# A change to a kernel

A Trainium2 kernel in raw Bass. Each change is traced through the code before it is run; then its result is given, and at the end why.

## The inputs

From the reference program:

~~~python
D_MODEL = 2048
BATCH = 1
SEQ = 256
DEPTH = 1
CHUNK = 64
D_MIX = D_MODEL
D_LRU = D_MIX // 2
D_POOL = D_MIX - D_LRU
LRU_HEADS = 16
LRU_HEAD_DIM = D_LRU // LRU_HEADS
CONV_WIDTH = 4
LRU_C = 8.0
POOL_WINDOWS = (2, 4, 8, 16)
POOL_GROUPS = len(POOL_WINDOWS)
POOL_GROUP_DIM = D_POOL // POOL_GROUPS
D_FF = ((8 * D_MODEL + 3 * 256 - 1) // (3 * 256)) * 256
N_MOD = 6
EPS = 1e-6
N_HEADS_MLA = 8
Q_LORA_RANK = 512
KV_LORA_RANK = 512
QK_NOPE_DIM = 128
QK_ROPE_DIM = 64
QK_HEAD_DIM = QK_NOPE_DIM + QK_ROPE_DIM
V_HEAD_DIM = 128
MLA_WIDTH = N_HEADS_MLA * V_HEAD_DIM
N_HEADS_SB = 8
SB_HEAD_DIM = 128
SB_WIDTH = N_HEADS_SB * SB_HEAD_DIM
D_FF_2 = -(-8 * D_MODEL // (3 * 256)) * 256
D_IN = Q_LORA_RANK + KV_LORA_RANK + QK_ROPE_DIM + 3 * SB_WIDTH + 2 * D_MODEL
Q_BLOCK = 128
ROPE_THETA = 10000.0
_drawn_inputs = setup_inputs
def setup_inputs(seed=0):
    out = dict(first_inputs(seed))
    for name, value in second_inputs(seed + 1).items():
        if name != "x":
            out[name + "_2"] = value
    return out
def setup_inputs(seed=0):
    import zlib
    import numpy as np
    out = dict(_drawn_inputs(seed))
    spreads = {}
    factors = {'g_norm_mix': 3.612,
     'b_conv': 4.468,
     'b_rg_a': 8.0,
     'b_rg_i': 8.0,
     'ls_pool': 2.705,
     'g_norm_ffn': 3.661,
     'g_norm1_2': 7.178,
     'g_norm2_2': 4.204,
     'g_q_latent_2': 8.0,
     'g_kv_latent_2': 8.0,
     'g_q_head_2': 8.0,
     'g_k_head_2': 8.0}
    for name, (base, spread) in spreads.items():
        noise = np.random.default_rng([zlib.crc32(name.encode()), seed]).standard_normal(out[name].shape)
        drawn = base * np.exp(spread * noise) if base else spread * noise
        out[name] = __import__('jax').numpy.asarray(drawn.astype(out[name].dtype))
    for name, factor in factors.items():
        out[name] = (out[name] * factor).astype(out[name].dtype)
    return out
~~~

## The kernel

This version passes the check below. Parts that the changes do not touch are left out, as marked.

~~~python
import numpy as np
from contextlib import ExitStack
import concourse.bass as bass
from concourse import mybir
F32 = mybir.dt.float32
F32R = mybir.dt.float32r
I32 = mybir.dt.int32
ALU = mybir.AluOpType
ACT = mybir.ActivationFunctionType
AX_X = mybir.AxisListType.X
T = 256
D = 2048
P = 128
KT = D // P
# ... lines 15 to 30 left out
BLOCKS = -(-_at // P)
PERM, TRI, EVEN, ODD, SB_ONE, SB_NEG, MLA_NEG, FREQ, SIGN, N_CONST = 0, 128, 256, 384, 512, 896, 1280, 1664, 1665, 1792
IDENT, ONES, INV, N_BASE = 0, 128, 256, 320
# ... lines 34 to 38 left out
LAT = [("A", 8), ("B", 12), ("C", 16), ("A", 0), ("B", 4), ("A", 20), ("B", 24)]
# ... lines 40 to 62 left out
class Count:
    def __init__(self):
        self.at, self.start, self.per, self.turn = 0, 0, 0, None
    def enter(self, turn, per):
        self.start, self.per, self.turn = self.at, per, turn
    def leave(self, turns):
        assert self.at - self.start == self.per, (self.at - self.start, self.per)
        self.at, self.per = self.start + self.per * turns, 0
    def value(self, more=0, times=1, over=1):
        n = (self.at + more) // over * times
        if not self.per:
            return n
        assert self.per % over == 0
        return self.turn * (self.per // over * times) + n
class Counts:
    def __init__(self):
        self.unit, self.sub = Count(), Count()
        self.A, self.B, self.C = Count(), Count(), Count()
        self.ada, self.ada_group = Count(), Count()
        self.gate, self.hid = Count(), Count()
        self.quad, self.chain = Count(), Count()
        self.all = dict(unit=self.unit, sub=self.sub, A=self.A, B=self.B, C=self.C, ada=self.ada,
                        ada_group=self.ada_group, gate=self.gate, hid=self.hid, quad=self.quad, chain=self.chain)
    def enter(self, turn, **per):
        for name, count in self.all.items():
            count.enter(turn, per.get(name, 0))
# ... lines 89 to 91 left out
ADA_AFTER = {n: [first + k * (last - first) // 15 for k in range(KT)] for n, first, last in ((16, 1, 13), (24, 3, 18))}
ADA_REST = [(n, k) for n in range(4, 10) for k in range(KT)]
# ... lines 94 to 96 left out
def build(nc, x, c_rows, positions, rows_src, weights, ada_w, base_const, att_const, rg_a, rg_i, w_pool, out):
    w_in, w_out, w_gate, w_up, w_down, w_in2, w_uq, w_ukv, w_pa, w_pb, w_out2, w_ffin2, w_ffout2 = weights
    with ExitStack() as ctx:
# ... lines 100 to 116 left out
        X = place("X", [P, 2, D])
        H = place("H", [P, KT, 2 * T], F32R)
# ... lines 119 to 121 left out
        YF = place("YF", [P, KT, T])
# ... lines 123 to 127 left out
        PRM = place("PRM", [P, BLOCKS * P])
        MOD = place("MOD", [P, 192])
        BASE = place("BASE", [P, N_BASE])
        CA = place("CA", [P, 32])
        MC = place("MC", [P, 16])
        SM = place("SM", [P, 64])
# ... lines 134 to 136 left out
        ident, ones = BASE[:, IDENT:IDENT + P], BASE[:, ONES:ONES + P]
        tiles = lambda a, n: rf[:, a * T:(a + n) * T]
        ADA = [tiles(64 + 4 * i, 4) for i in range(4)] + [tiles(n, 4) for n in (4, 8, 12, 40)]
        ACC = tiles(80, 4)
# ... lines 141 to 145 left out
        PS = [ctx.enter_context(nc.psum_tensor(f"PS{i}", [P, 2, 512], F32)) for i in range(4)]
        PAIR = dict(A=PS[0], B=PS[1], C=PS[2], D=PS[3])
        flat = lambda pair: PAIR[pair][:, :, :].rearrange("p a b -> p (a b)")
        four = lambda pair: flat(pair).rearrange("p (a b) -> p a b", a=4)
        SMALL, MISC = PS[3][:, 0, :], PS[3][:, 1, :]
        tap = lambda j, t: PRM[:, COL["w_conv"] + 8 * j + t:COL["w_conv"] + 8 * j + t + 1]
# ... lines 152 to 162 left out
        LEFT, RIGHT = ([yf[:, 5 * WIDE + 272 * n + at:5 * WIDE + 272 * n + at + w] for n in range(4)]
                       for at, w in ((0, 144), (144, 128)))
        POOLED = [YF[:, 12:16, :], R[:, 16:20, :]]
        FT = [tiles(48 + 2 * n, 2).rearrange("p (a b) -> p a b", a=4) for n in range(4)]
        GT_ROW, GF_ROW = tiles(24, 8), tiles(32, 8)
        TMP = tiles(40, 4).rearrange("p (a b) -> p a b", a=2)
        JUNK = [tiles(44, 2), tiles(46, 2)]
        DIAG = tiles(48, 8).rearrange("p (a b) -> p a b", a=KT)
# ... lines 171 to 176 stand in the diff
        KR = lambda hp, a: 28 + 2 * (hp % 2) + a
        gf_at = COL["g_norm_final"]
        gf_row = next(src for block_at, r, n, c0, c1, src in rows_src if (block_at * P + r, n) == (gf_at, KT))\
            .rearrange("(o r) n -> o (r n)", o=1)
        sem = lambda n: ctx.enter_context(nc.semaphore(n))
        raw_in = [sem(f"raw_in{i}") for i in range(4)]
        hi_done, lo_done, pe_sub = sem("hi_done"), sem("lo_done"), sem("pe_sub")
        pe_tb = sem("pe_tb")
        free = {p: sem(f"free_{p}") for p in "ABC"}
        ada_in = [sem(f"ada_in{i}") for i in range(8)]
        ada_op, ada_red, ada_bias = sem("ada_op"), sem("ada_red"), sem("ada_bias")
# ... lines 188 to 197 left out
        diag_done, gt_mm, gt_row = sem("diag_done"), sem("gt_mm"), sem("gt_row")
# ... lines 199 to 206 left out
        lat_sq, lat_ss, lat_ms, lat_rt, lat_ev, ang_done, trig_done = (
            sem(n) for n in ("lat_sq", "lat_ss", "lat_ms", "lat_rt", "lat_ev", "ang_done", "trig_done"))
# ... lines 209 to 218 left out
        def _(sp):
            c = Counts()
            def slot_free():
                last = 2 * (c.unit.at - 4)
                if any(first <= last < end for first, end in NATIVE):
                    sp.wait_ge(pe_sub, last + 2)
                elif last >= 0:
                    sp.wait_ge(lo_done, c.unit.value(-3, times=2) - native_before(last))
                c.unit.at += 1
                return (c.unit.at - 1) % 4
            def load(w, k, col):
                slot = slot_free()
                sp.dma_start(RAW[slot][:, :, :], w[:, bass.ds(k, 4), bass.ds(col, COLS)]).then_inc(raw_in[slot], 16)
            def group(w, col, kq=4):
                for q in range(kq):
                    load(w, 4 * q, col)
            def ffn(wg, gcol, wu, ucol, wd):
                def gate_up(i):
                    group(wg, gcol + i * COLS)
                    group(wu, ucol + i * COLS)
                def down(i):
                    for n in range(4):
                        load(wd, i * 4, n * COLS)
                gate_up(0)
                gate_up(1)
                down(0)
                with sp.Fori(2, NF - 1) as i:
                    c.enter(i - 2, unit=12)
                    gate_up(i)
                    down(i - 1)
# ... lines 249 to 257 left out
            sp.wait_ge(ada_op, 4)
# ... lines 259 to 261 left out
            for col in (2 * LRU + COLS, LRU, LRU + COLS):
                group(w_in, col)
# ... lines 264 to 267 left out
            group(w_in2, OFF + 2048)
            group(w_in2, OFF + 2560)
            group(w_in2, 0)
            group(w_in2, 512)
            with sp.Fori(0, 2) as i:
                c.enter(i, unit=8)
                group(w_in2, OFF + i * 1024)
                group(w_in2, OFF + 512 + i * 1024)
# ... lines 276 to 280 left out
            with sp.Fori(3, 7) as i:
                c.enter(i - 3, unit=8)
                group(w_in2, OFF + i * 1024)
                group(w_in2, OFF + 512 + i * 1024)
# ... lines 285 to 298 left out
            with sp.Fori(0, 2) as i:
                c.enter(i, unit=4)
                group(w_pb, i * 2 * COLS, 2)
                group(w_pb, i * 2 * COLS + COLS, 2)
            c.leave(2)
            for g in MERGED:
                group(w_pa, g * COLS, 2)
            for q in MERGED:
                load(w_out2, 4 * q, 0)
            for g in range(1, 4):
                group(w_out2, g * COLS)
            ffn(w_ffin2, 0, w_ffin2, D_FF, w_ffout2)
            assert c.unit.at == N_UNITS
# ... lines 312 to 321 left out
        def landed(eng, c):
            n = c.unit.at
            extra = sum(v for u, v in EXTRA.items() if u % 4 == n % 4 and u <= n)
            eng.wait_ge(raw_in[n % 4], c.unit.value(0, times=16, over=4) + 16 * (1 + extra))
        @block.gpsimd
        def _(pool):
            c = Counts()
            def ada(layer, col):
                for k in range(KT):
                    slot = c.ada.at % 4
                    pool.wait_ge(ada_op, c.ada.value(-3))
                    pool.dma_start(ADA[slot], ada_w[layer][:, k, bass.ds(col, ADA_COLS)])\
                        .then_inc(ada_in[slot], 16)
                    c.ada.at += 1
            def ada_quad(q):
                for k in range(KT):
                    slot = c.ada.at % 8
                    if c.ada.at >= 8:
                        pool.wait_ge(ada_op, c.ada.value(-7))
# ... lines 341 to 343 left out
                    c.ada.at += 1
            def step(ins):
                c.chain.at += 1
                ins.then_inc(pool_chain, 1)
                pool.wait_ge(pool_chain, c.chain.value())
# ... lines 349 to 357 left out
            for b in (4, 5, 6, 7, 8, 9, 10, 11):
                ada(0, b * ADA_COLS)
            pool.wait_ge(x_step, 4)
            pool.dma_start(GF_ROW, gf_row.to_broadcast([P, D])).then_inc(gf_in, 16)
            with pool.Fori(0, 10) as i:
                c.enter(i, ada=KT)
                ada(1, i * ADA_COLS)
            c.leave(10)
            pool.wait_ge(ada_op, c.ada.value())
            pool.dma_start(CON, att_const).then_inc(con_in, 16)
            pool.dma_start(tiles(73, 1).bitcast(I32), positions.to_broadcast([P, T])).then_inc(pos_in, 16)
            pool.wait_ge(free["B"], B_PROJ + 2)
            for g in (10, 11):
                ada(1, g * ADA_COLS)
        @block.scalar
        def _(act):
            c = Counts()
            def step(ins):
                c.chain.at += 1
                ins.then_inc(act_chain, 1)
                act.wait_ge(act_chain, c.chain.value())
            def hi(n=1):
                for _ in range(n):
                    half, slot = c.sub.at % 2, c.unit.at % 4
# ... lines 382 to 389 left out
                    c.unit.at += half
            def copy_out(pair, dst, func=ACT.Copy):
                act.wait_ge(pe_sub, c.sub.value(-2))
                nc.scalar.activation(dst, flat(pair), func).then_inc(free[pair], 1)
# ... lines 394 to 430 left out
            def root(k, tb):
                act.wait_ge(ms_ready, 2 * k + tb)
                nc.scalar.activation(RS[:, 2 * tb:2 * tb + 2], MS[:, 2 * tb:2 * tb + 2], ACT.Sqrt, scale=1.0 / D)\
                    .then_inc(rt_ready, 1)
            def root_table(k):
                nc.scalar.activation(SM[:, 60 + k:61 + k], ones[:, 0:1], ACT.Sqrt)
            def affine_first(q):
                act.wait_ge(mc_done, q + 1)
                for t in range(4):
                    at = 4 * q + t
                    ins = nc.scalar.activation(XT[q][:, t, :], XT[q][:, t, :], ACT.Identity, scale=MC[:, at:at + 1],
                                               bias=MOD[:, at:at + 1])
                ins.then_inc(h_hi, 1)
            def affine(k, n, shift, pairs):
# ... lines 445 to 448 left out
                for t in range(4):
                    ins = nc.scalar.activation(FT[n % 4][:, t, :], PAIR[pairs[q % 2]][:, tb, t * P:(t + 1) * P],
                                               ACT.Identity, scale=MC[:, 4 * q + t:4 * q + t + 1],
                                               bias=MOD[:, shift + 4 * q + t:shift + 4 * q + t + 1])
                ins.then_inc(ft_in, 1)
            def boundary(k, groups, shift, pairs):
# ... lines 455 to 458 left out
                act.wait_ge(ada_bias, groups)
# ... lines 460 to 474 left out
            def gate_row(k, n):
                act.wait_ge(gt_mm, 4 * k + n + 1)
                nc.scalar.activation(GT_ROW[:, n * 512:(n + 1) * 512], MISC, ACT.Copy).then_inc(gt_row, 1)
# ... lines 478 to 485 left out
            def ffn(k, skip, final=False):
                def gate():
# ... lines 488 to 490 left out
                    nc.scalar.activation(G, flat("A"), ACT.Silu).then_inc(gate_done, 1)
                    c.gate.at += 1
                def hidden(dst=HID):
                    act.wait_ge(hid_t, c.hid.value(1))
                    nc.scalar.activation(dst[:, :, 0:T], four("B"), ACT.Copy).then_inc(hid_hi, 1)
# ... lines 496 to 540 left out
            soft = SM[:, 8:16]
            act.wait_ge(prm_ready, 1)
            step(nc.scalar.activation(soft, PRM[:, COL["lru_lambda"]:COL["lru_lambda"] + 8], ACT.Abs))
# ... lines 544 to 547 left out
            c.unit.at, c.sub.at = 12, 24
            def conv_first_tap(t):
                nc.scalar.activation(R[:, 24 + t, :], R[:, t, :], ACT.Identity, scale=tap(3, t),
                                     bias=PRM[:, COL["b_conv"] + t:COL["b_conv"] + t + 1]).then_inc(conv_first, 1)
            def sigmoids(n):
                act.wait_ge(rg_mm, 4 * n + 4)
                name, kind = ("b_rg_a", "b_rg_i")[n // 2], n // 2
                for t in range(n % 2 * 4, n % 2 * 4 + 4):
                    nc.scalar.activation(R[:, 32 + 8 * kind + t, :], flat("C")[:, t % 4 * T:(t % 4 + 1) * T],
                                         ACT.Sigmoid, bias=PRM[:, COL[name] + t:COL[name] + t + 1]).then_inc(rg_sig, 1)
# ... lines 558 to 560 left out
            def pool_out(n):
                for t in range(4):
                    act.wait_ge(pool_mm, 4 * n + t // 2 * 2 + 2)
                    at = COL["ls_pool"] + 4 * n + t
                    nc.scalar.activation(YF[:, 8 + 4 * n + t, :], four("C")[:, t, :], ACT.Copy, scale=PRM[:, at:at + 1])\
# ... lines 566 to 568 left out
            nc.scalar.activation(tiles(0, 4), flat("A"), ACT.Copy).then_inc(free["A"], 1)
            hi(2)
            act.wait_ge(pe_sub, 22)
            nc.scalar.activation(tiles(4, 4), flat("B"), ACT.Copy).then_inc(free["B"], 1)
            act.wait_ge(pe_sub, 24)
            act.wait_ge(free["A"], 1)
            act.wait_ge(free["B"], 1)
            for t in range(4):
                conv_first_tap(t)
            for s in range(2, 24):
                hi()
                if s == 2:
                    nc.scalar.activation(tiles(16, 4), flat("C"), ACT.Copy).then_inc(free["C"], 1)
# ... lines 582 to 588 left out
                if s in (16, 17):
                    act.wait_ge(c8_done, 1)
                    act.wait_ge(rg_sig, 8)
                    for t in range(4 * (s - 16), 4 * (s - 16) + 4):
                        nc.scalar.activation(R[:, t, :], R[:, 32 + t, :], ACT.Exp, scale=SM[:, t:t + 1])\
# ... lines 594 to 596 left out
                if s == 19:
                    copy_out("B", tiles(8, 4))
                if s in (21, 22):
                    act.wait_ge(a_done, 8)
                    for t in range(4 * (s - 21), 4 * (s - 21) + 4):
                        nc.scalar.activation(R[:, 32 + t, :], R[:, 32 + t, :], ACT.Tanh, scale=SM[:, t:t + 1])\
# ... lines 603 to 607 left out
            nc.scalar.activation(tiles(12, 4), flat("A"), ACT.Copy).then_inc(free["A"], 1)
# ... lines 609 to 611 left out
            act.wait_ge(free["B"], 2)
            nc.scalar.activation(tiles(8, 8), tiles(8, 8), ACT.Gelu_apprx_tanh).then_inc(gelu_done, 1)
            for n in range(4):
                gate_row(0, n)
# ... lines 616 to 618 left out
            c.unit.at, c.sub.at = U_FFN1, 2 * U_FFN1
            def w_out_squares(k, steps):
                for g in range(4):
                    for s in range(8):
                        if g or s >= 2:
                            hi()
                        if g == 0 and s in (3, 5, 7):
                            gate_row(k, (s - 3) // 2)
                        if g == 1 and s == 1:
                            gate_row(k, 3)
# ... lines 629 to 639 left out
            for s in range(16):
                hi()
                if s == 1:
                    copy_out("B", tiles(28, 4))
# ... lines 644 to 646 left out
            for s in range(16):
                hi()
                if s == 1:
                    copy_out("B", tiles(12, 4))
# ... lines 651 to 656 left out
                if s == 11:
                    act.wait_ge(lat_ms, 1)
                    nc.scalar.activation(YF[:, 8:10, :], YF[:, 8:10, :], ACT.Sqrt).then_inc(lat_rt, 1)
            hi(2)
            copy_out("B", tiles(20, 4))
            for hp in range(4):
                for s in range(16):
# ... lines 664 to 667 left out
                    if s == 1 and hp:
                        copy_out("B", tiles(8 * hp + 28, 4), ACT.Sigmoid)
# ... lines 670 to 693 left out
            copy_out("B", tiles(60, 4), ACT.Sigmoid)
# ... lines 695 to 717 left out
            act.wait_ge(free["B"], B_LAT)
            for hp in range(4):
# ... lines 720 to 723 left out
                for a in range(2):
                    for qb, (k0, k1) in enumerate(((0, 128), (128, 384))):
                        n = 2 * a + qb
                        ins = nc.scalar.activation(SC[:, a, k0:k1], SC[:, a, k0:k1], ACT.Exp, bias=SM[:, n:n + 1],
                                                   accum_out=SM[:, 4 + n:5 + n])
# ... lines 729 to 731 left out
                nc.scalar.activation(SC, PAIR["B"][:, :, 0:384], ACT.Copy).then_inc(pt_ev, 1)
# ... lines 733 to 744 left out
            split([(free["A"], A_LAT + 2), (free["B"], B_LAT + 2)], first=0)
# ... lines 746 to 748 left out
            assert c.unit.at == N_UNITS
        @block.vector
        def _(dve):
            c = Counts()
            def step(ins):
                c.chain.at += 1
                ins.then_inc(dve_chain, 1)
                dve.wait_ge(dve_chain, c.chain.value())
            def lo(n=1):
                for _ in range(n):
                    half, slot = c.sub.at % 2, c.unit.at % 4
# ... lines 760 to 764 left out
                    c.unit.at += half
            def ada(kt, layer, acc=ACC):
                slot = c.ada.at % (8 if c.ada.at < 4 * KT else 4)
                if c.ada.at < 4 * KT:
                    dve.wait_ge(ada_in[slot], c.ada.at // 8 * 16 + 16)
                else:
                    dve.wait_ge(ada_in[slot], c.ada.value(4 - 2 * KT, times=16, over=4))
                scalar = CA[:, 16 * layer + kt:16 * layer + kt + 1]
                if kt == 0:
                    if c.ada_group.at:
                        dve.wait_ge(ada_red, c.ada_group.value())
                    ins = nc.vector.tensor_scalar(acc, ADA[slot], scalar, None, ALU.mult)
                else:
                    dve.wait_ge(ada_op, c.ada.value())
                    ins = nc.vector.scalar_tensor_tensor(acc, ADA[slot], scalar, acc, ALU.mult, ALU.add)
                ins.then_inc(ada_op, 1)
                c.ada.at += 1
            def ada_beside(layer, s, subs):
                for kt in range(KT):
                    if ADA_AFTER[subs][kt] == s:
                        ada(kt, layer)
                if s == subs - 1:
                    ada_end()
            def ada_end():
                dve.wait_ge(ada_red, c.ada_group.value(1))
                if c.ada_group.at < 4:
                    q = c.ada_group.at
                    quad = lambda t: t[:, 0:32].rearrange("p (w n) -> p w n", w=2)[:, :, 4 * q:4 * q + 4]
                    nc.vector.tensor_tensor(quad(MOD), SMALL[:, 0:8].rearrange("p (w n) -> p w n", w=2), quad(PRM), ALU.add)\
                        .then_inc(ada_bias, 1)
# ... lines 795 to 802 stand in the diff
                    c.quad.at += 1
                    dve.wait_ge(h_hi, c.quad.value())
                    nc.vector.tensor_tensor(H[:, 4 * q:4 * q + 4, T:2 * T], src[:, 4 * q:4 * q + 4, :],
                                            H[:, 4 * q:4 * q + 4, 0:T].bitcast(F32), ALU.subtract).then_inc(h_quad, 1)
            def mean_squares(k, squares):
                dve.wait_ge(sq_ready, squares)
                step(nc.vector.tensor_reduce(RS1, SS[:, 0:8].rearrange("p (a b) -> p a b", a=2), AX_X, ALU.add))
                nc.vector.tensor_scalar(RS1, RS1, 1.0 / D, EPS, ALU.mult, ALU.add).then_inc(ms_ready, 1)
            def modulation(gain, scale, groups, more=None):
                dve.wait_ge(ada_bias, groups)
                ins = nc.vector.scalar_tensor_tensor(MC[:, :], MOD[:, scale:scale + 16], 1.0, PRM[:, gain:gain + 16],
                                                     ALU.add, ALU.mult)
                if more is not None:
                    step(ins)
                    ins = nc.vector.tensor_tensor(MC[:, :], MC[:, :], PRM[:, more:more + 16], ALU.mult)
# ... lines 818 to 832 left out
            def diagonals(k, gate):
                if k:
                    dve.wait_ge(gt_mm, 4 * k)
                for t in range(KT):
                    ins = nc.vector.tensor_scalar(DIAG[:, t, :], ident, MOD[:, gate + t:gate + t + 1], None, ALU.mult)
                    if t % 4 == 3:
                        ins.then_inc(diag_done, 1)
            def gated(src, k, n):
                dve.wait_ge(gt_row, 4 * k + n + 1)
                return nc.vector.tensor_tensor(TMP, src, row(GT_ROW, n), ALU.mult)
            def add_gated(k, n):
                nc.vector.tensor_tensor(chunk(X, n), TMP, chunk(X, n), ALU.add).then_inc(x_step, 1)
                dve.wait_ge(x_step, 4 * k + n + 1)
            def last_half(pair, k, tb, freed, end):
                if tb == 0:
                    dve.wait_ge(pe_tb, k + 1)
                    dve.wait_ge(gt_row, 4 * k + 4)
# ... lines 850 to 857 left out
                ins = nc.vector.tensor_tensor(X[:, tb, 1536:2048], TMP[:, tb, :], X[:, tb, 1536:2048], ALU.add)
# ... lines 859 to 869 left out
            def stats(k, tb, squares):
                dve.wait_ge(sq_ready, squares + tb)
                ms = MS[:, 2 * tb:2 * tb + 2]
                if k == 2:
                    step(nc.vector.tensor_reduce(ms, SUMS[:, :, tb, :], AX_X, ALU.add))
                    step(nc.vector.tensor_scalar(ms[:, 0:1], ms[:, 0:1], EPS * D, None, ALU.add))
                    ins = nc.vector.scalar_tensor_tensor(ms[:, 1:2], ms[:, 0:1], EPS, ms[:, 1:2], ALU.mult, ALU.add)
                else:
                    step(nc.vector.tensor_reduce(TOTAL[:, tb:tb + 1], SS[:, 4 * tb:4 * tb + 4], AX_X, ALU.add))
                    ins = nc.vector.tensor_scalar(ms, TOTAL[:, tb:tb + 1].to_broadcast([P, 2]), EPS * D, None, ALU.add)
# ... lines 880 to 935 left out
            def ffn(gate, k, a_free, c_free, groups, skip, layers):
                def product(back=2):
                    dve.wait_ge(pe_sub, c.sub.value(-back))
                    dve.wait_ge(gate_done, c.hid.value(1))
                    nc.vector.tensor_tensor(G, flat("B"), G, ALU.mult).then_inc(up_done, 1)
                def hidden(dst=HID):
                    dve.wait_ge(hid_hi, c.hid.value(1))
                    nc.vector.tensor_tensor(dst[:, :, T:2 * T], four("B"), dst[:, :, 0:T].bitcast(F32), ALU.subtract)\
                        .then_inc(hid_lo, 1)
                    c.hid.at += 1
                def add_down(n, back=2):
                    dve.wait_ge(pe_sub, c.sub.value(-back))
                    pair = "AC"[n % 2]
                    nc.vector.tensor_tensor(chunk(yt, n), PAIR[pair][:, :, :], chunk(yt, n), ALU.add)\
# ... lines 950 to 953 left out
                def fold_add(n):
                    step(nc.vector.tensor_tensor(chunk(X, n), TMP, chunk(X, n), ALU.add))
# ... lines 956 to 979 left out
                            hidden()
                        if s in (20, 22):
                            add_down((s - 20) // 2, 3)
                        if layer is not None:
                            ada_beside(layer, s, subs)
                body(skip=skip, subs=16, up=False, previous=False)
                step(nc.vector.memset(yf, 0.0))
                body(previous=False, layer=layers[0])
# ... lines 988 to 994 stand in the diff
                body(layer=layers[1], rows=True)
                for s in range(16):
                    lo()
                    if s == 1:
                        product(10)
                    if s in (0, 2):
                        add_down(2 + s // 2, 3)
                    if s == 2:
# ... lines 1003 to 1024 left out
            def modulation_quad(q):
# ... lines 1026 to 1028 left out
                dve.wait_ge(ada_bias, q + 1)
                nc.vector.scalar_tensor_tensor(MC[:, at], MOD[:, 16 + 4 * q:20 + 4 * q], 1.0, PRM[:, gain:gain + 4], ALU.add,
                                               ALU.mult).then_inc(mc_done, 1)
            def window_bands():
                dve.wait_ge(x_turned, 4)
                step(nc.vector.memset(yf[:, 0:5 * WIDE], 0.0))
                step(nc.vector.tensor_copy(BAND[0][:, 16:16 + P], ident))
                for g in range(4):
                    s = 1 << g
                    step(nc.vector.tensor_tensor(BAND[g + 1][:, 16:], BAND[g][:, 16:], BAND[g][:, 16 - s:WIDE - s], ALU.add))
                for g in range(4):
# ... lines 1040 to 1044 left out
                    ins = nc.vector.tensor_tensor(LEFT[g][:, 0:16], LEFT[g][:, 0:16], ident[:, 0:16], ALU.subtract)
# ... lines 1046 to 1048 left out
            for g in range(4):
                for kt in range(KT):
                    ada(kt, 0, (ACC, G)[g % 2])
                    if g == 0 and kt == 9:
                        dve.wait_ge(prm_t, 1)
                        nc.vector.tensor_copy(PRM[:, :], MISC[:, 0:BLOCKS * P]).then_inc(prm_ready, 1)
# ... lines 1055 to 1062 left out
                    if g == 2 and kt == 12:
                        dve.wait_ge(lam_done, 1)
                        step(nc.vector.scalar_tensor_tensor(SM[:, 0:8], PRM[:, COL["lru_lambda"]:COL["lru_lambda"] + 8],
                                                            0.0, SM[:, 8:16], ALU.min, ALU.subtract))
                        nc.vector.tensor_scalar(SM[:, 0:8], SM[:, 0:8], 8.0, None, ALU.mult).then_inc(c8_done, 1)
            modulation_quad(3)
            split_affine(3)
            c.unit.at, c.sub.at = 12, 24
            rest = iter(ADA_REST)
            def ada_rest():
                n, kt = next(rest)
                ada(kt, 0, (ACC, G)[n % 2])
                if n >= 5 and kt == 6:
                    ada_end()
            def convolution(t):
                dve.wait_ge(conv_first, t + 1)
                for n, j in enumerate((2, 1, 0)):
# ... lines 1080 to 1082 left out
                    nc.vector.scalar_tensor_tensor(R[:, 24 + t, s:T], R[:, t, 0:T - s], tap(j, t), R[:, 24 + t, s:T],
                                                   ALU.mult, ALU.add).then_inc(conv_step, 1)
# ... lines 1085 to 1096 left out
            nc.vector.scalar_tensor_tensor(tiles(48, 8), tiles(48, 8), 1.0, tiles(32, 8), ALU.add, ALU.mult)\
# ... lines 1098 to 1105 left out
            for t in range(8):
                ins = nc.vector.tensor_tensor_scan(R[:, 24 + t, :], R[:, t, :], R[:, 40 + t, :], 0.0, ALU.mult, ALU.add)
# ... lines 1108 to 1113 left out
            dve.wait_ge(ada_bias, 6)
# ... lines 1115 to 1133 left out
            c.unit.at, c.sub.at = U_FFN1, 2 * U_FFN1
            modulation(COL["g_norm_ffn"], mod_at(0, 4), 10)
            boundary("B", 1, 4, 8)
# ... lines 1137 to 1148 left out
            for s in range(16):
                lo()
                ada_beside(1, s, 16)
                if s == 8:
                    dve.wait_ge(lat_ss, 2)
                    nc.vector.tensor_scalar(YF[:, 8:10, :], MISC.rearrange("p (a b) -> p a b", a=2), 1.0 / 512, EPS,
                                            ALU.mult, ALU.add).then_inc(lat_ms, 1)
# ... lines 1156 to 1158 left out
                if s in (14, 15):
                    n = s - 14
                    name = ("g_q_latent_2", "g_kv_latent_2")[n]
                    for t in range(4):
                        ins = nc.vector.scalar_tensor_tensor(R[:, 4 * n + t, :], R[:, 4 * n + t, :],
                                                             PRM[:, COL[name] + t:COL[name] + t + 1], YF[:, 8 + n, :],
# ... lines 1165 to 1171 left out
            def angle(n):
# ... lines 1173 to 1179 left out
                step(nc.vector.tensor_scalar(turns, ang, float(1 / (2 * np.pi)), quarter, ALU.mult, ALU.add))
                step(nc.vector.tensor_copy(whole, turns))
                step(nc.vector.tensor_copy(turns, whole))
                step(nc.vector.scalar_tensor_tensor(r, turns, -c1, ang, ALU.mult, ALU.add))
                step(nc.vector.scalar_tensor_tensor(r, turns, -c2, r, ALU.mult, ALU.add))
                step(nc.vector.scalar_tensor_tensor(r, turns, -c3, r, ALU.mult, ALU.add))
                step(nc.vector.tensor_scalar(r, r, shift, 3.1415925, ALU.add, ALU.min))
                nc.vector.tensor_scalar(r, r, -3.1415925, None, ALU.max).then_inc(ang_done, 1)
            both = lambda at: CON[:, at:at + 384].rearrange("p (a b) -> p a b", a=1).to_broadcast([P, 2, 384])
            for hp in range(4):
                for s in range(16):
                    lo()
                    if s == 2:
# ... lines 1193 to 1195 left out
                        nc.vector.tensor_tensor(three(78), three(78), both(SB_NEG), ALU.add).then_inc(z_dve, 1)
                    if s == 6:
# ... lines 1198 to 1200 left out
                        nc.vector.scalar_tensor_tensor(tiles(84, 3), tiles(78, 3), 0.0, tiles(81, 3), ALU.max, ALU.add)\
# ... lines 1202 to 1217 left out
            def merge_b(g):
                dve.wait_ge(pe_sub, c.sub.value(-2))
                nc.vector.tensor_tensor(tiles(48 + 4 * g, 4), flat("C"), tiles(48 + 4 * g, 4), ALU.mult)\
                    .then_inc(free["C"], 1)
            col = lambda name: PRM[:, COL[name]:COL[name] + 1]
            def head_means(hp):
                dve.wait_ge(hd_ss, hp + 1)
                nc.vector.tensor_scalar(tiles(73, 4), flat("C"), 1.0 / 192, EPS, ALU.mult, ALU.add).then_inc(hd_ms, 1)
# ... lines 1226 to 1232 left out
            def heads_scaled(hp):
# ... lines 1234 to 1239 left out
                for n, tile in ((0, KPE), (1, R[:, 16 + hp, :])):
                    if n == 0 and hp:
                        continue
                    step(nc.vector.tensor_tensor(R[:, 86, :], SMALL[:, n * T:(n + 1) * T], CS[1], ALU.mult))
                    step(nc.vector.tensor_tensor(tile, tile, CS[0], ALU.mult))
                    step(nc.vector.tensor_tensor(tile, tile, R[:, 86, :], ALU.add))
# ... lines 1246 to 1262 left out
            for hp in range(4):
                dve.wait_ge(s_mm, hp + 1)
                step(nc.vector.scalar_tensor_tensor(SC, PAIR["A"][:, :, 0:384], 192 ** -0.5, both(MLA_NEG), ALU.mult,
                                                    ALU.add))
                for a in range(2):
                    for qb, (k0, k1) in enumerate(((0, 128), (128, 384))):
                        n = 2 * a + qb
                        ins = nc.vector.tensor_reduce(SM[:, n:n + 1], SC[:, a, k0:k1], AX_X, ALU.max)
                step(ins)
                nc.vector.tensor_scalar(SM[:, 0:4], SM[:, 0:4], -1.0, None, ALU.mult).then_inc(s_dve, 1)
# ... lines 1273 to 1277 left out
                step(nc.vector.reciprocal(SM[:, 8:12], SM[:, 4:8]))
                for a in range(2):
                    for qb, (k0, k1) in enumerate(((0, 128), (128, 384))):
                        n = 8 + 2 * a + qb
                        ins = nc.vector.tensor_scalar(SC[:, a, k0:k1], SC[:, a, k0:k1], SM[:, n:n + 1], None, ALU.mult)
# ... lines 1283 to 1290 left out
            def merge_a(n):
# ... lines 1292 to 1294 left out
                step(nc.vector.tensor_tensor(ga, flat(pair), ga, ALU.mult))
                dve.wait_ge(free["C"], C_PROJ)
                nc.vector.tensor_tensor(yf[:, 4 * g * T:4 * (g + 1) * T], ga, tiles(48 + 4 * g, 4), ALU.add)\
# ... lines 1298 to 1317 left out
            boundary("B", 3, B_PROJ + 2, 21)
# ... lines 1319 to 1322 left out
            assert c.unit.at == N_UNITS
        @block.tensor
        def _(pe):
# ... lines 1326 to 1381 left out
            def group(pair, src=H, k0=0, units=4, kind="W", quads=None, ada_after=None, counted=True, then={},
                      order=range(4), turned=None, tail=False):
                begin = 0
                if turned is not None:
                    k, pairs = turned
                    base = 8 * (k - 1)
                    def before(tb):
                        if tb == 0:
                            pe.wait_ge(ada_bias, c.ada_group.value())
                            pe.wait_ge(gt_row, 4 * k)
                            pe.wait_ge(free[pairs[1]], c.all[pairs[1]].value())
                            stay_warm(pairs[1], 20 if k == 2 else 10)
                            turn(k, 0, pairs)
                            stay_warm(pairs[1], 8)
                            turn(k, 1, pairs)
                            stay_warm(pairs[1], 8)
                        else:
                            turn(k, 3, pairs)
                        pe.wait_ge(h_tb, base + 2 * tb + 1)
                    by_tokens(pair, src, 0, True, before, lambda: turn(k, 2, pairs))
                    turn(k, 4, pairs)
                    turn(k, 5, pairs)
                    begin = 2
                    then = {**then, 3: lambda: [turn(k, n, pairs) for n in (6, 7)]}
                for s in range(begin, 2 * units):
                    if tail and s == 2 * units - 2:
                        by_tokens(pair, src, k0 + 4 * order[s // 2], False)
                        for at in (s, s + 1):
                            if at in then:
                                then[at]()
                        break
                    if turned is not None and s % 2 == 0:
                        pe.wait_ge(h_tb, base + 2 * (s // 2) + 2)
                    if quads is not None and s % 2 == 0:
# ... lines 1416 to 1422 stand in the diff
                pe.wait_ge(ada_op, c.ada_group.value(1, times=KT))
                if c.ada_group.at:
# ... lines 1425 to 1430 stand in the diff
                pe.wait_ge(ada_bias, c.ada_group.value())
                for q in range(4):
                    pe.wait_ge(xhat, q + 1)
                    if q >= 2:
                        pe.wait_ge(xt_in, q - 1)
                    o = four("DC"[q % 2])
                    for t in range(4):
                        for tb in range(2):
                            at = (4 * q + t) * P
                            ins = nc.tensor.transpose(o[:, t, tb * P:(tb + 1) * P], yt[:, tb, at:at + P], ident)
                    ins.then_inc(x_turned, 1)
            def stay_warm(pair, n):
                for _ in range(n):
                    nc.tensor.transpose(PAIR[pair][:, 1, 0:P], ident, ident)
            def turn(k, n, pairs):
                q, tb = PIECES[n]
                pe.wait_ge(xhat, 8 * k - 4 + n + 1)
                if q >= 2:
                    pe.wait_ge(ft_in, 8 * (k - 1) + PIECES.index((q - 2, tb)) + 1)
                for t in range(4):
                    at = (4 * q + t) * P
                    ins = nc.tensor.transpose(PAIR[pairs[q % 2]][:, tb, t * P:(t + 1) * P], x_hat_of(k)[:, tb, at:at + P],
                                              ident)
# ... lines 1454 to 1459 stand in the diff
                    pe.wait_ge(o_ev, 4)
                for t in range(4):
                    ins = mm(MISC[:, t * P:(t + 1) * P], ones, DIAG[:, 4 * n + t, :], True, True)
                ins.then_inc(gt_mm, 1)
            def w_out_groups(k, quads, order=range(4)):
                rows = {2: 0, 4: 1, 6: 2, 8: 3}
                def after(at):
                    if at in rows:
                        gate_row(k, rows[at])
                for g in range(4):
                    group("AB"[g % 2], kind="T", quads=quads if g == 0 else None,
                          then={s: lambda at=8 * g + s: after(at) for s in range(8)}, order=range(4) if g else order,
                          tail=g == 3)
            def raw_of(sub):
                unit = sub // 2
                pe.wait_ge(raw_in[unit % 4], 16 * (unit // 4) + 16)
                return RAW[unit % 4][:, sub % 2 * 2:sub % 2 * 2 + 2, :]
            def native(pair, src, quad, first, last, kind, then={}):
                used, o = c.all[pair], PAIR[pair]
                for s in range(2):
# ... lines 1480 to 1494 left out
                    if s in then:
                        then[s]()
# ... lines 1497 to 1509 left out
            def ffn(k, beside):
                def hid_turn(more=1):
                    pe.wait_ge(up_done, c.hid.value(more))
                    for t in range(4):
                        for tb in range(2):
                            ins = nc.tensor.transpose(four("B")[:, t, tb * P:(tb + 1) * P],
                                                      G[:, tb * 512 + t * P:tb * 512 + (t + 1) * P], ident)
                    ins.then_inc(hid_t, 1)
                def gate(then={}, **more):
                    group("A", kind="T", counted=False, then=then, **more)
                    c.gate.at += 1
                def up(**more):
                    if c.gate.at > 1:
                        pe.wait_ge(hid_lo, c.gate.value(-1))
                    group("B", kind="T", counted=False, **more)
                def down(ada_after=None, then=lambda n: {}):
                    pe.wait_ge(hid_lo, c.hid.value(1))
                    pe.wait_ge(gate_done, c.gate.value())
                    for n in range(4):
                        group("AC"[n % 2], kind="T", src=HID, units=1, ada_after=ada_after if n == 2 else None,
                              then=then(n))
                    c.hid.at += 1
# ... lines 1532 to 1536 left out
                down(ada_after=0)
                gate(previous)
                up()
                down(ada_after=0)
                with pe.Fori(3, NF - 2) as i:
                    c.enter(i - 3, sub=24, A=2, C=2, hid=1, gate=1, ada_group=1 * beside)
                    gate(previous)
                    up()
                    down(ada_after=0 if beside else None)
# ... lines 1546 to 1552 stand in the diff
                for at, (f, n) in enumerate(DOWN_LAST):
                    if at in (0, 2):
                        pe.wait_ge(hid_lo, c.hid.value(1 + f))
                    pair, src = "AC"[n % 2], (HID, HID_LAST)[f]
                    if at == 7:
                        by_tokens(pair, src, 0, False)
                    else:
                        sub(pair, src, 0, f == 0, False, "T")
# ... lines 1561 to 1563 left out
                c.hid.at += 2
            pe.wait_ge(base_in, 16)
            pe.wait_ge(c_in, 32)
            nc.tensor.transpose(MISC[:, 0:32], CRAW, ident[0:32, 0:32]).then_inc(c_t, 1)
# ... lines 1568 to 1570 left out
            for n in range(BLOCKS):
                ins = nc.tensor.transpose(MISC[:, n * P:(n + 1) * P], PRAW[:, n, :], ident)
# ... lines 1573 to 1575 left out
            for q in range(4):
                ada_sum((ACC, G)[q % 2])
                pe.wait_ge(h_hi, q + 1)
                for pair, kind in (("A", "W"), ("B", "W"), ("C", "T")):
                    native(pair, XT[q], q, q == 0, q == 3, kind)
            def gates(n):
# ... lines 1582 to 1589 left out
                for t in range(n % 2 * 4, n % 2 * 4 + 4):
                    mm(flat("C")[:, t % 4 * T:(t % 4 + 1) * T], tiles(48 + 4 * kind, 4)[:, t * P:(t + 1) * P],
# ... lines 1592 to 1615 left out
            group("A", kind="T", quads=Q_WIN1, then={3: lambda: ada_sum((ACC, G)[0]), 7: lambda: gates(0)})
            group("B", then={1: lambda: gates(1), 3: lambda: gates(2), 5: lambda: gates(3)})
            group("A", then={0: lambda: windows(0), 2: lambda: windows(1), 4: lambda: pool_products(0),
                             5: lambda: ada_sum((ACC, G)[1]), 7: lambda: pool_products(1)})
            def w_out_after(at):
                if at in SUM_IN_W_OUT:
                    ada_sum((ACC, G)[SUM_IN_W_OUT[at] % 2])
                if at in ROW_IN_W_OUT:
                    gate_row(0, ROW_IN_W_OUT[at])
# ... lines 1625 to 1637 left out
            group("A", kind="T", turned=(2, "DB"))
            group("B", kind="T")
            for _ in range(2):
                group("A")
                group("B", ada_after=5)
            def latents_sum():
                for n in range(2):
                    pe.wait_ge(lat_sq, n + 1)
                    for t in range(4):
# ... lines 1647 to 1653 stand in the diff
            value = lambda tile, h, tb: rf[:, (tile + 4 * (h // 4)) * T + tb * 512 + h % 4 * P:][:, 0:P]
            def logits(hp):
                if hp == 0:
                    pe.wait_ge(con_in, 16)
                    pe.wait_ge(free["C"], C_FFN1 + 1)
                else:
                    pe.wait_ge(y_ev, hp)
                for a, h in heads_of(hp):
# ... lines 1662 to 1665 left out
            def tails(hp):
                pe.wait_ge(sp_done, hp + 1)
                if hp == 0:
                    pe.wait_ge(ada_bias, 22)
                    pe.wait_ge(lat_ms, 1)
# ... lines 1671 to 1683 left out
            for hp in range(4):
                group("A", then={0: lambda: logits(hp), 6: lambda: tails(hp)})
                group("B", then={4: lambda: weighted(hp)})
            def head_sums(hp):
                pe.wait_ge(hd_sq, 1 + 3 * (hp + 1))
                pe.wait_ge(free["C"], C_LAT + max(hp - 1, 0))
                for n, (nope, rope, half) in enumerate(((78, 80, EVEN), (79, 80, ODD), (81, 77, EVEN), (82, 77, EVEN))):
                    o = flat("C")[:, n * T:(n + 1) * T]
# ... lines 1692 to 1694 left out
            def swaps(hp):
                if hp == 0:
                    pe.wait_ge(rope_in, 1)
                    mm(SMALL[:, 0:T], CON[:, PERM:PERM + P], KPE, True, True).then_inc(rope_swap, 1)
                pe.wait_ge(rope_in, hp + 2)
                mm(SMALL[:, T:2 * T], CON[:, PERM:PERM + P], R[:, 16 + hp, :], True, True).then_inc(rope_swap, 1)
            for n, (pair, tile) in enumerate(LAT):
                pe.wait_ge(h_quad, Q_LAT + (1 if n < 3 else 2))
                src, k0 = (HQ, 0) if n < 3 else (H, 4)
                group(pair, src, k0, units=1, kind="W" if n < 5 else "T")
# ... lines 1705 to 1709 left out
            pe.wait_ge(free["B"], B_LAT)
            pe.wait_ge(y_ev, 4)
            for hp in range(4):
# ... lines 1713 to 1729 left out
                for a in range(2):
                    for b in range(3):
                        n = slice(b * P, (b + 1) * P)
                        ins = nc.tensor.transpose(PAIR["B"][:, a, n], SC[:, a, n], ident)
# ... lines 1734 to 1742 left out
            for n in range(4):
                group("AB"[n % 2], units=2, quads=None if n else Q_PROJ_A)
# ... lines 1745 to 1748 left out
def kernel(**inputs):
# ... lines 1750 to 1764 left out
    for name, n in PARAMS:
        source = {"q_rope": "g_q_head_2", "k_rope": "g_k_head_2"}.get(name, name)
# ... lines 1767 to 1800 left out
    for at in (0, 2 * P):
# ... lines 1802 to 1804 left out
    out = nc.dram_tensor("out_0", (T, D), F32, kind="ExternalOutput").ap()
# ... lines 1806 to 1809 left out
    return r.results[0]["out_0"].reshape(1, T, D)
~~~

## The check

Each version is built for the chip and then run in the instruction-level simulator with its race detector on. The run must end, and the outputs must be finite and agree with the reference within bounds. A version can fail by a data race, a semaphore race, a deadlock, NaN or inf, wrong values, a read of memory that it has not written, or a refusal by the build. The simulator fills memory that was never written with NaN and refuses most reads of bytes that still belong to an earlier tile.

## Change 1, to the kernel above

~~~diff
--- before.py
+++ after.py
@@ -171,6 +171,7 @@
         GAINED = [tiles(56 + 4 * n, 4).rearrange("p (a b) -> p a b", a=2) for n in range(2)]
         SS, RS, MS = SM[:, 32:48], SM[:, 48:52], SM[:, 52:56]
         RS1, TOTAL = SM[:, 48:50], SM[:, 56:58]
+        SUM8 = SM[:, 16:24]
         SUMS = SS.rearrange("p (g t n) -> p g t n", g=2, t=2)
         chunk = lambda t, n: t[:, :, n * 512:(n + 1) * 512]
         row = lambda t, n: t[:, n * 512:(n + 1) * 512].rearrange("p (a b) -> p a b", a=1).to_broadcast([P, 2, 512])
@@ -795,8 +796,13 @@
                     c.ada_group.at += 1
                     return
                 at = c.ada_group.value(0, times=8)
-                nc.vector.tensor_tensor(MOD[:, bass.ds(at, 8)], SMALL[:, 0:8], PRM[:, bass.ds(at, 8)], ALU.add)\
-                    .then_inc(ada_bias, 1)
+                if c.ada_group.at < 10:
+                    nc.vector.tensor_tensor(MOD[:, bass.ds(at, 8)], SMALL[:, 0:8], PRM[:, bass.ds(at, 8)], ALU.add)\
+                        .then_inc(ada_bias, 1)
+                else:
+                    step(nc.vector.tensor_reduce(SUM8, flat("D").rearrange("p (a b) -> p a b", a=8), AX_X, ALU.add))
+                    nc.vector.tensor_tensor(MOD[:, bass.ds(at, 8)], SUM8, PRM[:, bass.ds(at, 8)], ALU.add)\
+                        .then_inc(ada_bias, 1)
                 c.ada_group.at += 1
             def split(n_quads=4, src=YF, first=0):
                 for q in range(first, first + n_quads):
@@ -988,7 +994,7 @@
                 body(layer=layers[0])
                 with dve.Fori(3, NF - 2) as i:
                     beside = layers[1] is not None
-                    c.enter(i - 3, unit=12, sub=24, hid=1, ada=KT * beside, ada_group=1 * beside)
+                    c.enter(i - 3, unit=12, sub=24, hid=1, ada=KT * beside, ada_group=1 * beside, chain=1 * beside)
                     body(layer=layers[1])
                 c.leave(NF - 5)
                 dve.wait_ge(ada_bias, groups)
@@ -1416,7 +1422,7 @@
                         pe.wait_ge(h_quad, quads + s // 2 + 1)
                     sub(pair, src, k0 + 4 * order[s // 2] + s % 2 * 2, s == 0, s == 2 * units - 1, kind, counted)
                     if s == ada_after:
-                        ada_sum()
+                        ada_turn()
                     if s in then:
                         then[s]()
             def ada_sum(acc=ACC):
@@ -1425,6 +1431,13 @@
                     pe.wait_ge(ada_bias, c.ada_group.value())
                 for j in range(8):
                     ins = mm(SMALL[:, j:j + 1], acc[:, j * P:(j + 1) * P], ones[:, 0:1], True, True)
+                ins.then_inc(ada_red, 1)
+                c.ada_group.at += 1
+            def ada_turn():
+                pe.wait_ge(ada_op, c.ada_group.value(1, times=KT))
+                pe.wait_ge(ada_bias, c.ada_group.value())
+                for j in range(8):
+                    ins = nc.tensor.transpose(flat("D")[:, j * P:(j + 1) * P], ACC[:, j * P:(j + 1) * P], ident)
                 ins.then_inc(ada_red, 1)
                 c.ada_group.at += 1
             def turn_first():
@@ -1454,6 +1467,8 @@
                 ins.then_inc(x_turned, 1)
             def gate_row(k, n):
                 pe.wait_ge(diag_done, 4 * k + n + 1)
+                if k == 1 and n == 0:
+                    pe.wait_ge(ada_bias, c.ada_group.value())
                 if k or n:
                     pe.wait_ge(gt_row, 4 * k + n)
                 if k == 2:
@@ -1546,7 +1561,9 @@
                 c.leave(NF - 5)
                 gate({3: hid_turn, 5: lambda: gate_row(k, 0)})
                 up(then={1: lambda: gate_row(k, 1), 5: lambda: gate_row(k, 2)})
-                down(ada_after=0 if beside else None, then=lambda n: {1: lambda: gate_row(k, 3)} if n == 0 else {})
+                rows_read = lambda: pe.wait_ge(gt_row, 4 * k + 4)
+                down(ada_after=0 if beside else None,
+                     then=lambda n: {0: {1: lambda: gate_row(k, 3)}, 1: {7: rows_read}}.get(n, {}))
                 gate(previous)
                 up()
                 pe.wait_ge(gate_done, c.gate.value())
@@ -1647,7 +1664,7 @@
                         ins = mm(MISC[:, n * T:(n + 1) * T], ones, YF[:, 4 * n + t, :], t == 0, t == 3)
                     ins.then_inc(lat_ss, 1)
             group("A", then={6: latents_sum})
-            group("B", ada_after=5)
+            group("B", ada_after=5, then={4: lambda: pe.wait_ge(lat_ms, 1)})
             sub("C", H, 0, True, False, "K")
             sub("C", H, 8, False, True, "K")
             heads_of = lambda hp: ((0, 2 * hp), (1, 2 * hp + 1))
~~~

### Trace

1. Hunks in order.
(a) `SUM8 = SM[:, 16:24]` is a new name in SM.
(b) DVE `ada_end`: for groups from 10 on, a `tensor_reduce` over `flat("D")` (both banks of PS[3], SMALL and MISC) goes into SUM8 with a `step`, then an add goes into MOD with `ada_bias`.
(c) DVE `c.enter` in the ffn loop gains `chain=1 * beside`.
(d) PE `group` calls `ada_turn()` instead of `ada_sum()`.
(e) `ada_turn` makes eight fp32 transposes of ACC into `flat("D")`, then increments `ada_red`.
(f) `gate_row` gains a wait on `ada_bias` for k 1, n 0.
(g) PE ffn `down` after the loop gains `rows_read` under n 1, key 7.
(h) The last latent-side `group("B", ada_after=5)` gains a wait on `lat_ms` at key 4.

2. Arithmetic. Before, column j was `acc[:, j*P:(j+1)*P].T @ ones`, a sum over 128 partitions. Now the transpose puts column c on partition c, and the reduce over the innermost 128 gives the same sum. `flat("D")` viewed as `a=8` gives [P, 8, 128], reduced to [P, 8]. The values agree up to rounding.

3. Operand legality. Each transpose writes 128 fp32 columns: j 0 to 3 lie in bank 0 and j 4 to 7 in bank 1, so none crosses a bank. ACC and `ident` are already used as fp32 operands. VectorE may read PSUM, and the reduce has one PSUM input and an SBUF output. The add reads only SBUF. This closes.

4. Which groups take the new path? Quads are 0 to 3 and `ADA_REST` gives 4 to 9, all through direct `ada_sum` calls. D_FF is 5632 and COLS 512, so NF is 11. Ffn 1 runs `down(ada_after=0)` twice (10, 11), `Fori(3, 9)` six times (12 to 17), and the rows body (18). The two `group("B", ada_after=5)` calls are 19 and 20, and the last is 21, which matches `pe.wait_ge(ada_bias, 22)`. Ffn 2 has 22 and 23. Every group from 10 on comes through `ada_after`, and the DVE test `c.ada_group.at < 10` picks the same set. Producer and consumer agree.

5. Chain count. In the DVE loop one `step` is traced per trip when `beside`, and enter declares 1. `leave` asserts `self.at - self.start == self.per`, which holds. On the first trip the wait is start+1, on the middle trip (turn 3) start+4, on the last (turn 5) start+6. Ffn 2 has `beside` 0 and no step. The reduce-to-add dependence through SUM8 is held by that wait, as the Trainium skill's VectorE page requires for a same-engine read after write.

6. SUM8 bytes. The printed SM users are 0:16, 32:48, 48:58 and 60 onward, so 16:24 overlaps none of them. The next reduce needs `ada_red`, whose `ada_turn` waited for the earlier group's `ada_bias`, so the previous add has read SUM8. ACC is rewritten at kt 0 only after `ada_red`. Both close.

7. The old sum touched 8 columns of bank 0. The new one also fills MISC, so each MISC user near groups 10 to 23 matters. At `turned=(2, "DB")`, `before` waits on `ada_bias`. ScalarE's reads of D there precede the `h_tb` waits that the group makes for each piece, and those waits come before group 19's `ada_turn`. This closes.

8. Latents. `latents_sum` writes MISC after sub 6. DVE reads MISC at s 8 and increments `lat_ms`. PE waits for it after sub 12 (key 4 of B), before `ada_turn` after sub 13. DVE needs only `lat_ss`, already issued at sub 6, so there is no cycle. B has four units and s reaches 7, so key 4 runs.

9. The start of the gate rows in ffn 1. `gate_row(1, 0)` comes after sub 5 and waits for `ada_bias` 18, so group 17's reduce of MISC is finished. DVE issues that reduce in the last loop trip, with no need of row 0. This closes.

10. The end of the gate rows. PE issues row 3 under `{1: lambda: gate_row(k, 3)}` at n 0. It writes MISC, and ScalarE copies it out with `activation(GT_ROW..., MISC, ACT.Copy).then_inc(gt_row, 1)`, reaching `gt_row` 8 for k 1. Then n 1 runs, and n 2 does sub 0 and `ada_turn` (group 18), whose j 4 to 7 overwrite MISC. Does `rows_read` order them? It sits at `1: {7: rows_read}`. `down` calls `group(..., units=1, ...)`, whose loop is `for s in range(begin, 2 * units)`, that is s 0 and 1 only. `if s in then` never meets 7. The wait is never emitted.

11. Does another wait stand in? `ada_turn` waits for `ada_op` 19*16 = 304 and for `ada_bias` 18; both come from DVE and neither concerns ScalarE's read. The pair-A release for n 2 comes from DVE's `add_down(0)`. The weight waits inside `sub` could order it only if ScalarE places its row 3 copy ahead of the `hi` for sub 20. Those ScalarE ffn lines are left out. DVE's matching `add_down(0)` sits at s 20 after its `lo`; a copy placed there on ScalarE would have no order before `ada_turn`. In the w_out code a row copy follows one sub after PE's row, which would give an incidental order. The printed code gives no direct closure.

12. Consequence if unordered: TensorE writes bank 1 of PS[3] while ScalarE reads all 512 columns of it. The PSUM page of the Trainium skill calls that pairing on one bank and quadrant a collision, and the row could also receive transposed ACC data. Row 3 would feed the last quarter of the ffn gate.

13. Ffn 2. Groups 22 and 23 end before the loop. `gate_row(3, 0)` has no `ada_bias` wait, but later DVE work such as `hid_lo` from the six loop trips is waited for by PE and follows those reduces. Nothing new appears in the rows body, since `beside` is 0.

14. Weighing. Values, counts, space and operands hold, and no cycle was found. The open place is the dead key 7: PE's write of MISC for group 18 against ScalarE's read of row 3. A data race with a PSUM bank conflict is the forecast; a pass remains possible if the unseen order of ScalarE's `hi` calls covers the copy.

Verdict before the run: it fails with a data race (chance of passing: 36 in 100).

### Result

The version failed with a data race.

~~~text
PsumBankConflict: PSUM bank conflict (core 0): PE WRITE(PS3) and the earlier Activation READ(PS3) both use PSUM bank 7, partitions 0-31, and nothing orders them: the earlier instruction is Activation instruction #436 and engine PE is only synchronized with Activation instructions through #435.
Prior Instruction I-2051 : ACT Activation wait:S[gt_mm]>=8 out=[dt.float32@R_49_set+7680:[[22528, 128], [1, 512]]] in=[dt.float32@PS3_set+512:[[1024, 128], [1, 512]], 0, 1, 0] func=ActivationFunctionType.Copy  update:S[gt_row]++1
Current Instruction I-9444 :  PE Matmult out=[dt.float32@PS3_set+512:[[1024, 128], [1, 128]]] in=[dt.float32@BASE_68_set:[[320, 128], [1, 128]], dt.float32@R_49_set+20992:[[22528, 128], [1, 128]]] start_tensor_calc=True stop_tensor_calc=True is_transpose=True tile_size=(128, 128) tile_position=(0, 0) 
~~~

## Trying a fix

Step 10 found it: with `units=1` the loop `for s in range(begin, 2 * units)` never meets key 7, so `rows_read` is never emitted. I-2051 is ScalarE's row 3 copy out of MISC (`gt_mm` 8, #436), I-9444 a transpose of `ada_turn`, ordered only through #435.

~~~diff
--- before.py
+++ after.py
@@ -1564,5 +1564,5 @@
                 rows_read = lambda: pe.wait_ge(gt_row, 4 * k + 4)
                 down(ada_after=0 if beside else None,
-                     then=lambda n: {0: {1: lambda: gate_row(k, 3)}, 1: {7: rows_read}}.get(n, {}))
+                     then=lambda n: {0: {1: lambda: gate_row(k, 3)}, 1: {1: rows_read}}.get(n, {}))
                 gate(previous)
                 up()
~~~

Key 1 of n 1 is reached, so PE waits for `gt_row` 8 after sub 19, before sub 20 and `ada_turn`. That count comes from the reported copy itself. The copy waits only for `gt_mm` 8, and PE was already ordered behind the instruction before it, so a cycle is unlikely. The wait is also new in ffn 2, for `gt_row` 16, likely at the same place. What remains is a second conflict on PS[3] that this one hid. Chance of passing: 87 in 100.

The patched version passed the check.

The run confirms that `rows_read` at key 1 orders ScalarE's row 3 copy before `ada_turn`, and no hidden fault or cycle showed; the patched version was not run on a chip. This cures the fault. The wait stands earlier than the fault needs: PE waits at the end of n 1, not just before the transposes. It also stands in ffn 2, where `beside` is 0 and no `ada_turn` follows. The hunks that the failing version already had were not tested alone.

## Why change 1 failed

A TensorE write and a ScalarE read on one bank and quadrant have to be ordered, disjoint columns or not; the rule is on the Trainium skill's PSUM page. By that page an overlap on a chip raises a collision and mostly returns wrong data; not run. Before the change `ada_sum` wrote only `SMALL[:, j:j + 1]`, in the other bank, so the row copy out of MISC needed no order against it.

The trace in hindsight. Step 10 decided it, by running `range(begin, 2 * units)` as s 0 and 1 against key 7. Step 12 named the right pair and bank. Recounted, these hold: NF 11, six loop trips, row group 18, `ada_op` 304, `ada_bias` 18.

Step 11 rested on left-out ScalarE lines and stayed open. The message settles it: no wait of PE covers the copy. The pass of the patched version shows that the other uses of PS[3] that the trace weighed, in steps 7, 8, 9 and 13, raise nothing in the simulator.

To carry over. When a PSUM write grows from a few columns of one bank to a second bank, find what orders each other engine's use of that bank in the same quadrants. Where that is a wait in a callback keyed by a loop index, check that the index is reached with this call's `units`.
